# A change to a kernel

A Trainium2 kernel in raw Bass. Each change is traced through the code before it is run; then its result is given, and at the end why.

## The inputs

From the reference program:

~~~python
D_MODEL = 1024
BATCH = 1
SEQ = 256
DEPTH = 1
DEC_BATCH = 8
DEC_SEQ = 4
PAST_LEN = 2048
PAGE_SIZE = 128
D_MIX = D_MODEL
D_ATTN = D_MIX // 2
D_SSM = D_MIX - D_ATTN
HEAD_DIM = 64
N_HEADS = D_ATTN // HEAD_DIM
N_KV_HEADS = 2
GQA_GROUP = N_HEADS // N_KV_HEADS
WINDOW = 128
SSM_GROUP = 16
N_SSM_GROUPS = D_SSM // SSM_GROUP
SSM_STATE = 64
N_EXPERTS = 32
TOP_K = 4
D_FF = D_MODEL
SWIGLU_LIMIT = 7.0
SWIGLU_ALPHA = 1.702
MOE_BLOCK = 128
RMS_EPS = 1e-6
NEG_INF = -1e30
D_KV = N_KV_HEADS * HEAD_DIM
D_IN_PROJ = D_ATTN + 2 * D_KV + D_SSM
kernel_name = 'hymba_swa_sink_s5_moe_step'
~~~

The reference program's inputs, by name, type and shape:

~~~text
x_prompt: float32 [1, 256, 1024]
x_sample: float32 [8, 4, 1024]
cache_k: float32 [1, 8, 128, 2, 64]
cache_v: float32 [1, 8, 128, 2, 64]
state_ssm_re: float32 [1, 8, 32, 64]
state_ssm_im: float32 [1, 8, 32, 64]
norm_mix_g: float32 [1, 1024]
w_in: float32 [1, 1024, 1280]
q_norm_g: float32 [1, 64]
k_norm_g: float32 [1, 64]
attn_sinks: float32 [1, 8]
ssm_lambda_re: float32 [1, 32, 64]
ssm_lambda_im: float32 [1, 32, 64]
ssm_b_re: float32 [1, 32, 64, 16]
ssm_b_im: float32 [1, 32, 64, 16]
ssm_c_re: float32 [1, 32, 16, 64]
ssm_c_im: float32 [1, 32, 16, 64]
ssm_d: float32 [1, 32, 16]
ssm_log_dt: float32 [1, 32]
w_glu: float32 [1, 512, 1024]
b_glu: float32 [1, 1024]
attn_out_norm_g: float32 [1, 512]
ssm_out_norm_g: float32 [1, 512]
w_out: float32 [1, 1024, 1024]
norm_ffn_g: float32 [1, 1024]
w_router: float32 [1, 1024, 32]
b_router: float32 [1, 32]
w_gate_up: float32 [1, 32, 1024, 2048]
b_gate_up: float32 [1, 32, 2048]
w_down: float32 [1, 32, 1024, 1024]
b_down: float32 [1, 32, 1024]
~~~

## The kernel

This version passes the check below. Parts that the changes do not touch are left out, as marked.

~~~python
import numpy as np
import concourse.bass as bass
from concourse import mybir
F32 = mybir.dt.float32
I32 = mybir.dt.int32
U32 = mybir.dt.uint32
ALU = mybir.AluOpType
ACT = mybir.ActivationFunctionType
AX = mybir.AxisListType
P = 128
D = 1024
KT = D // P
# ... lines 13 to 17 left out
CT = DS // P
HD = 64
NG, SG, SS = 32, 16, 64
ST = NG * SS // P
# ... lines 22 to 42 left out
L = 4
# ... lines 44 to 48 left out
ROUND_MAGIC = 1.5 * 2.0 ** 23
LOG_EXP_SET = 6
GELU_C = float(np.sqrt(2 / np.pi))
C_GMIX, C_GFFN, C_GQ, C_GK, C_GATT, C_GSSM, C_BA, C_BG, C_D, C_SINK, C_BR = np.cumsum(
    [0, 8, 8, 1, 1, 4, 4, 4, 4, 4, 10]).tolist()
N_COLS = C_BR + NE
def build(nc, a):
    base = nc.sbuf_base
    base += -base % 32
    marks = {"at": base}
    def sb(name, shape, at, dt=F32):
        t = nc.alloc_sbuf_tensor_at(name, [P] + list(shape), dt, offset=base + at)
        return t
    def sz(*shape):
        return int(np.prod(shape)) * 4
    GU, DN = 0, 65536
    REST = 131072
    gu_ring = [sb(f"gu_ring{k}", [2 * D], GU + k * 8192) for k in range(8)]
    dn_ring = [sb(f"dn_ring{k}", [2, D], DN + k * 8192) for k in range(8)]
    w_in = sb("w_in", [10, KT, P], GU)
    s_p0 = sb("s_p0", [8, P], GU)
    s_p1 = sb("s_p1", [8, 2 * P], GU + 4096)
    pT = sb("pT", [42 * P], GU + 16384)
    sq_a = sb("sq_a", [CT, T], GU)
    s_s = sb("s_s", [2, SAMPLE_KEYS], GU + 40960)
    E = sb("E", [2, ST, PC], GU + 49408)
    yT = sb("yT", [CT, T], GU + 49408)
    uN = sb("uN", [CT, L, NC], GU + 49408)
    kT = sb("kT", [T], GU + 57600)
    vT = sb("vT", [T], GU + 58752)
    v_tok = sb("v_tok", [3, P], GU + 59904)
    q_s = sb("q_s", [CT * NSAMP], GU + 61440)
    p_tab = sb("p_tab", [2, ST, 3], GU + 61952)
    e_tab = sb("e_tab", [2, ST, 9], GU + 62464)
    f_tab = sb("f_tab", [2, ST, 8], GU + 63616)
    V = sb("V", [ST, 2, L + 1, 32], DN)
    W1c = sb("W1c", [L, 2, CT, P], DN + 20480)
    Tz = sb("Tz", [ST, P], DN + 20480)
    G_rot = sb("G_rot", [8, 2, NC], DN + 28672)
    a_h0 = sb("a_h0", [ST, 2, NB], DN + 33280)
    d_sel = sb("d_sel", [CT, 32], DN + 34304)
    c_sel = sb("c_sel", [32], DN + 34816)
    W1 = sb("W1", [4, 2, CT, P], DN + 36864)
    w_glu = sb("w_glu", [CT, D], DN + 36864)
    cacheK = sb("cacheK", [NB, WIN], DN + 53248)
    cacheV = sb("cacheV", [NB, P], DN + 57344)
    bT = sb("bT", [2, CT, P], DN + 61440)
    o = REST
    xT = sb("xT", [KT, T], o); o += 9216
    XG = o
    xg = sb("xg", [KT, T], o)
    r_scan = sb("r_scan", [ST, 2, NC], o); o += 9216
    W16 = o; o += 16384
    Hin = r_scan
    w_out = sb("w_out", [CT, D], W16)
# ... lines 104 to 109 stand in the diff
    xsq = sb("xsq", [KT, T], QQ)
    uT = sb("uT", [CT, T], o)
    U4 = sb("U4", [4, CT, NC], o); o += 4608
    WK = o
    p1 = sb("p1", [2, T], o); p2 = sb("p2", [2, T], o + 2304)
    v_rot = sb("v_rot", [2, T], o + 4608)
    g_rot = [sb(f"g_rot{b}", [2, T], o + 6912 + b * 2304) for b in range(2)]
    b_raw = sb("b_raw", [2, CT, P], WK)
    bb_tmp = sb("bb_tmp", [2, CT, P], WK + 4096)
    c1 = sb("c1", [8, 2, PC], WK)
    c2 = sb("c2", [8, 2, PC], WK + 4096)
    w_rot = sb("w_rot", [8, 2, NC], WK + 8192)
    vv = sb("vv", [5, T], WK + 8192)
    t1 = sb("t1", [2, ST, 4], WK + 13952)
    t2 = sb("t2", [2, ST, 4], WK + 14464)
    o += 14976
    ident = sb("ident", [P], o); o += 512
    ones = sb("ones", [P], o); o += 512
    block_ones = sb("block_ones", [P], o); o += 512
    tri = sb("tri", [P], o); o += 512
    scan_pat = sb("scan_pat", [T], o)
    gT_s = sb("gT_s", [T], o); o += 1152
    iota = sb("iota", [P], o); o += 512
    CTB = o
    cT = sb("cT", [2, ST, 32], o)
    mask_p = sb("mask_p", [2 * P], o)
    mask_s = sb("mask_s", [SAMPLE_KEYS], o + 1024); o += 6144
    cols = sb("cols", [N_COLS], o); o += 352
    h0 = sb("h0", [ST, 2, NB], o); o += 1024
    h_last = sb("h_last", [ST, 2, NB + 1], o); o += 1152
    st_mx = sb("st_mx", [24], o); st_neg = sb("st_neg", [18], o + 96)
    st_sum = sb("st_sum", [18], o + 192); st_snk = sb("st_snk", [18], o + 288); o += 384
    mag = sb("mag", [ST], o); o += 64
    mag4 = sb("mag4", [ST], o); o += 64
    a_st = sb("a_st", [2, ST], o); o += 128
    a_four = sb("a_four", [2, ST], o); o += 128
    flag = sb("flag", [8], o, I32); o += 32
    b_gu = sb("b_gu", [NE * 16], o); o += 2048
    goh_s = sb("goh_s", [3, P], o)
    b_dn = sb("b_dn", [NE * KT], o); o += 1024
    w_r = sb("w_r", [KT, NE], o); o += 1024
    assert base + o <= nc.sbuf_usable_end, (base + o, nc.sbuf_usable_end)
    par = sb("par", [3, NPAR], W16)
    par_t = [sb(f"par_t{k}", [NPAR], W16 + 3 * sz(NPAR) + k * sz(NPAR)) for k in range(11)]
    x2sq = sb("x2sq", [4, T], WK)
    lgT = sb("lgT", [T], WK + 9600)
    sumT = sb("sumT", [T], WK + 10752)
    fold = sb("fold", [NE], WK + 13952)
    o = W16
    x_tok = [sb(f"x_tok{t}", [D], o + 4096 * t) for t in range(3)]; o += 12288
    gath = sb("gath", [HALF], o); o += 2048
    xe = sb("xe", [4, 2, SLOTS], o); o += 2048
    ye = sb("ye", [HALF], o); o += 2048
    th = sb("th", [4, 2, SLOTS], o); o += 2048
    hT = sb("hT", [4, 2, SLOTS], o); o += 2048
# ... lines 165 to 214 left out
    banks = nc.alloc_psum_tensor("banks", [P, 8 * 512], F32)
    pb = [banks[:, 512 * k:512 * k + 512] for k in range(8)]
# ... lines 217 to 219 left out
    def S(name):
        if name not in sems:
            sems[name] = nc.alloc_semaphore(name)
        return sems[name]
    x_in = [S(f"x_in{h}") for h in range(2)]
    for n in ("par_in cols_in b_in ones_in const_in c_in mask_in cache_in wglu_in wout_in "
# ... lines 226 to 228 left out
              "par_dve par_act w1c_ready v_zero_ready v_power bt_turned bt_ready tz_zero k_ready kd_ready tz_ready "
# ... lines 230 to 251 left out
        order[who] += 1
        ins.then_inc(S(who + "_order"), 1)
        eng.wait_ge(S(who + "_order"), order[who])
    def col(k, n=P):
        return cols[0:n, k:k + 1]
    def wide(ap, axis, n):
        shape = list(ap.shape)
        return ap.unsqueeze(axis).to_broadcast(shape[:axis] + [n] + shape[axis:])
    SCORES = [("p0", 0, 0), ("p0", 1, 0), ("p1", 0, 0), ("p1", 0, 1), ("p1", 1, 0), ("p1", 1, 1),
              ("s", 0, 0), ("s", 0, 1), ("n", 0, 0), ("s", 1, 0), ("s", 1, 1), ("n", 1, 0)]
    TURNS = [("p0", 0, 0), ("p0", 1, 0), ("p1", 0, 0), ("p1", 0, 1), ("p1", 1, 0), ("p1", 1, 1),
             ("s", 0, 0), ("s", 0, 1), ("n", 0, 0), ("s", 1, 0), ("s", 1, 1), ("n", 1, 0)]
    PT_AT, at = [], 0
    for kind, _, _ in TURNS:
        PT_AT.append(at)
        at += 1 if kind == "n" else 4
    assert at == 42
    def load_gu(sp, x, k):
        sp.dma_start(gu_ring[k][:], a["w_gu"][bass.ds(x, 1), k].rearrange("o p f -> (o p) f")).then_inc(gu_in[k], 16)
    def load_dn(sp, x, c, j):
        k = 4 * j + c
        sp.dma_start(dn_ring[k][:], a["w_dn"][bass.ds(x, 1), c].rearrange("o p k f -> (o p) k f")).then_inc(dn_in[k], 16)
    def first_gu(sp, slots):
        for k in slots:
            sp.dma_start(gu_ring[k][:], a["w_gu"][0, k]).then_inc(gu_in[k], 16)
    def first_dn(sp, j):
        for c in range(4):
            sp.dma_start(dn_ring[4 * j + c][:], a["w_dn"][j, c]).then_inc(dn_in[4 * j + c], 16)
    def load_others(sp):
        regs = [sp.alloc_register(f"sp_at{k}") for k in range(3)]
        def expert_at(k, p):
            sp.reg_load(regs[k], ord_e[0:1, p:p + 1] if isinstance(p, int) else ord_e[0:1, bass.ds(p, 1)])
            return sp.snap(regs[k], min_val=0, max_val=NE - 1)
        def gu(x, p_before):
            for k in range(8):
                sp.wait_ge(S("gu_used"), p_before * 8 + (k + 1))
                load_gu(sp, x, k)
        sp.wait_ge(S("order_ready"), 1)
        def dn(x, p_before, j):
            for c in range(4):
                sp.wait_ge(S("dn_used"), p_before * 4 + (c + 1))
                load_dn(sp, x, c, j)
        with sp.Fori(0, PAIRS - 2) as i:
            x = [expert_at(k, i * 2 + (k + 1)) for k in range(3)]
            gu(x[0], i * 2)
            dn(x[1], i * 2, 0)
            gu(x[1], i * 2 + 1)
            dn(x[2], i * 2 + 1, 1)
        x = [expert_at(k, NE - 3 + k) for k in range(3)]
        gu(x[0], NE - 4)
        dn(x[1], NE - 4, 0)
        gu(x[1], NE - 3)
        gu(x[2], NE - 2)
        dn(x[2], NE - 3, 1)
    def vsq(c):
# ... lines 307 to 316 stand in the diff
            S("y_ready"), 1)
    def gelu_tmp(c):
        return qT[:, c]
    def gelu_square(act, c):
        if c == 0:
            act.wait_ge(S("y_ready"), 16)
        nc.scalar.activation(gelu_tmp(c), yT[:, c], ACT.Square).then_inc(S("ysq_ready"), 1)
    def gelu_tanh(act, c):
        act.wait_ge(S("y_poly"), c + 1)
        nc.scalar.activation(gelu_tmp(c), gelu_tmp(c), ACT.Tanh, scale=GELU_C).then_inc(S("tanh_ready"), 1)
    block = nc.Block()
    block.__enter__()
    @block.sync
    def _(sp):
        for h in range(2):
            sp.dma_start(xT[:, 4 * h:4 * h + 4, :], a["xT"][:, 4 * h:4 * h + 4, :]).then_inc(x_in[h], 16)
        for c in range(CT):
            sp.dma_start(w_in[:, c], a["w_in"][:, c]).then_inc(wu_in[c], 16)
        for c in range(3):
            sp.dma_start(w_in[:, 4 + 2 * c:6 + 2 * c], a["w_in"][:, 4 + 2 * c:6 + 2 * c]).then_inc(wq_in[c], 16)
        sp.dma_start(cacheK[:], a["cacheK"]).then_inc(S("cache_in"), 16)
        sp.dma_start(cacheV[:], a["cacheV"]).then_inc(S("cache_in"), 16)
        sp.dma_start(w_r[:], a["w_r"]).then_inc(S("late_in"), 16)
        sp.dma_start(b_gu[:], a["b_gu"]).then_inc(S("late_in"), 16)
        sp.dma_start(b_dn[:], a["b_dn"]).then_inc(S("late_in"), 16)
        for d in range(L):
            tau = L - 1 - d
            sp.wait_ge(S("w1c_ready"), d + 1)
            for j in range(4):
                sp.dma_start(W1[32 * tau:32 * tau + 32, j], W1c[32 * j:32 * j + 32, d]).then_inc(S("w1_in"), 16)
        sp.wait_ge(S("v_zero_ready"), 2)
        sp.dma_start(mask_p[:], a["mask_p"]).then_inc(S("mask_in"), 16)
        sp.dma_start(mask_s[:], a["mask_s"]).then_inc(S("mask_in"), 16)
        sp.dma_start(w_out[:], a["w_out"][:, 0:CT]).then_inc(S("wout_in"), 16)
        sp.wait_ge(S("qk_ready"), 2)
        sp.wait_ge(S("v_tok_ready"), 3)
        sp.wait_ge(S("v_ready"), 1)
        sp.dma_start(a["new_k"][:], kT[:, P:T]).then_inc(S("out_done"), 16)
        sp.dma_start(a["new_v"][:], vT[:, P:T]).then_inc(S("out_done"), 16)
# ... lines 356 to 361 stand in the diff
        first_gu(sp, range(0, 6))
        sp.wait_ge(S("y_done"), 4)
        sp.wait_ge(S("hlast_ready"), 2)
        first_dn(sp, 0)
        sp.wait_ge(S("outA_done"), KT)
        sp.dma_start(w_out[:], a["w_out"][:, CT:2 * CT]).then_inc(S("wout_in"), 16)
        sp.wait_ge(S("glu_done"), 8)
        sp.wait_ge(S("out_done"), 64)
        first_gu(sp, range(6, 8))
        first_dn(sp, 1)
        sp.wait_ge(S("sn_ready"), CT)
        sp.dma_start(entries[:], a["entries"]).then_inc(S("late_in"), 16)
        load_others(sp)
        sp.wait_ge(S("list_ready"), 1)
        items = sp.value_load(flag[0:1, 0:1], min_val=0, max_val=ITEMS)
        n = sp.alloc_register("sp_items")
        x_reg = sp.alloc_register("sp_expert")
        sp.reg_load(n, flag[0:1, 0:1])
        with sp.If_cmp(n, 0, "IS_GT"):
            with sp.Fori(0, n) as j:
                sp.reg_load(x_reg, list_e[0:1, bass.ds(j, 1)])
                x = sp.snap(x_reg, min_val=0, max_val=NE - 1)
                for k in range(8):
                    sp.wait_ge(S("gu_used"), j * 8 + (8 * (NE - 1) + k + 1))
                    load_gu(sp, x, k)
                for c in range(4):
                    sp.wait_ge(S("dn_used"), j * 4 + (4 * (NE - 1) + c + 1))
                    load_dn(sp, x, c, 0)
        for k, c in enumerate((0, 2, 1, 3)):
            sp.wait_ge(S("acc_done"), items * 4 + (4 * NE + k + 1))
            sp.dma_start(a["y"][:, c::4], xT[:, c::4]).then_inc(S("out_done"), 16)
        sp.wait_ge(S("out_done"), 16 * 8)
    @block.tensor
    def _(pe):
        def mm(out, lhsT, rhs, start, stop, **kw):
            return nc.tensor.matmul(out, lhsT, rhs, start=start, stop=stop, **kw)
        pe.wait_ge(S("ones_in"), 16)
        for k in range(KT):
            pe.wait_ge(S("xsq_ready"), k + 1)
            last = mm(pb[4][:, 0:T], ones[:], xsq[:, k], k == 0, k == KT - 1)
        last.then_inc(S("sum_ready"), 1)
        pe.wait_ge(S("xg_ready"), KT)
        for c in range(CT):
            pe.wait_ge(wu_in[c], 16)
            for k in range(KT):
                last = mm(pb[c][:, 0:T], w_in[:, c, k], xg[:, k], k == 0, k == KT - 1)
            last.then_inc(S("u_proj"), 1)
        SUM_BANK = (7, 4, 7, 4, 7)
        def head_sums(i):
            pe.wait_ge(S("sq_ready"), i + 1)
            if i == 1:
                pe.wait_ge(S("ms_ready"), 1)
            if i >= 2:
                pe.wait_ge(S("vs_ready"), i - 1)
            mm(pb[SUM_BANK[i]][:, 0:T], block_ones[:], qsq[:], True, True).then_inc(S("qk_sum"), 1)
# ... lines 417 to 450 left out
        def kernels():
# ... lines 452 to 460 left out
            last.then_inc(S("k_ready"), 1)
        def outputs(j):
            for q in range(CT):
                t = 4 * q + j
                out = pb[j][:, q * NC:(q + 1) * NC]
                mm(out, Tz[:, t], U4[:, j, q], True, False)
# ... lines 467 to 506 left out
                elif kind == "p1":
                    src = s_p1[:, 4 * kv + i, part * P:(part + 1) * P]
                elif kind == "s":
                    src = s_s[:, kv, (4 * part + i) * WIN:(4 * part + i + 1) * WIN]
                else:
                    src = s_s[:, kv, NB * WIN:]
                m = src.shape[1]
                last = pe.transpose(bank[0:m, i * P:(i + 1) * P], src, ident[:])
            last.then_inc(S("pt_turned"), 1)
        def values(n):
            bank = pb[5 + n % 2]
            pe.wait_ge(S("pt_ready"), 12)
            if n == 2:
                pe.wait_ge(S("a_part_ready"), 1)
            for kv in range(2):
                out = bank[HD * kv:HD * kv + HD, :]
                d = slice(HD * kv, HD * kv + HD)
                at = [PT_AT[k] * P for k, u in enumerate(TURNS) if u[1] == kv]
                if n == 0:
                    last = mm(out, v_tok[:, 0, d], pT[:, at[0]:at[0] + 512], True, True, tile_position=(0, HD * kv))
                elif n == 1:
                    for b in range(2):
                        last = mm(out, v_tok[:, b, d], pT[:, at[1 + b]:at[1 + b] + 512], b == 0, b == 1,
                                  tile_position=(0, HD * kv))
                else:
                    pe.wait_ge(S("cache_in"), 32)
                    for b in range(NB):
                        f = at[3 + b // 4] + (b % 4) * P
                        mm(out[:, 0:P], cacheV[:, b, d], pT[:, f:f + P], b == 0, False, tile_position=(0, HD * kv))
                    last = mm(out[:, 0:P], v_tok[0:NSAMP, 2, d], pT[0:NSAMP, at[5]:at[5] + P], False, True,
                              tile_position=(0, HD * kv))
            last.then_inc(S("pv_ready"), 1)
        turn_b(0)
        pe.wait_ge(S("v_ready"), 1)
        pe.wait_ge(S("vs_ready"), 5)
        for t, (f, n) in enumerate(TT):
            pe.transpose(pb[7][0:n, t * P:(t + 1) * P], vT[:, f:f + n], ident[:]).then_inc(S("v_turned"), 1)
        turn_b(1)
        for n in range(6):
            score(n)
        kernels()
        inputs(0)
        for n in range(6, 12):
            score(n)
        for n in range(6):
            turn(n)
        inputs(1)
        for n in range(6, 12):
            turn(n)
        for n in range(3):
            values(n)
        def out_a(m):
            if m >= 4:
                pe.wait_ge(S("xmid_ready"), m - 3)
            for k in range(CT):
# ... lines 562 to 568 stand in the diff
        pe.wait_ge(S("hin_ready"), 2)
        outputs(0)
        pe.wait_ge(S("asq_ready"), 4)
        mm(pb[3][:, 0:T], ones[:], sq_a[:, 0], True, True).then_inc(S("asum_ready"), 1)
        outputs(1)
        outputs(2)
        pe.wait_ge(S("av_ready"), 1)
        outputs(3)
        for m in range(1, KT):
            out_a(m)
        pe.wait_ge(S("wglu_in"), 16)
        for n in range(2 * CT):
            m = n // 2 + CT * (n % 2)
            if n >= 4:
                pe.wait_ge(S("ga_ready" if n % 2 == 0 else "th_glu"), n // 2 - 1)
            for k in range(CT):
                if n == 0:
                    pe.wait_ge(S("gelu_ready"), k + 1)
                last = mm(pb[n % 4][:, 0:T], w_glu[:, k, m * P:(m + 1) * P], yT[:, k], k == 0, k == CT - 1)
            last.then_inc(S("glu_done"), 1)
        pe.wait_ge(S("xmid_ready"), KT)
        for c in range(CT - 1):
            pe.wait_ge(S("ssq_ready"), c + 1)
            mm(pb[4][:, 0:T], ones[:], vsq(c), c == 0, False)
        pe.wait_ge(S("late_in"), 48)
        pe.wait_ge(S("xmid_ready"), KT)
        for i in range(2):
            for q in range(4):
                last = mm(pb[6][NE * q:NE * q + NE, i * P:(i + 1) * P],
                          b_dn[:].rearrange("p (e k) -> p k e", k=KT)[:, 2 * q + i], ident[:], True, True,
                          tile_position=(0, NE * q))
        last.then_inc(S("bdn_turned"), 1)
        def router_part(h):
            def square(q):
                pe.wait_ge(S("x2sq_ready"), 4 * h + q + 1)
                return mm(pb[4][NE * q:NE * q + NE, 0:T], ones[:, 0:NE], x2sq[:, q], h == 0, h == 1,
                          tile_position=(0, NE * q))
            def logit(q):
                k, g = 4 * h + q, (q + 1) % 4
                pe.wait_ge(S("xn_ready"), k + 1)
                return mm(pb[7][NE * g:NE * g + NE, 0:T], w_r[:, k], xg[:, k], h == 0, h == 1, tile_position=(0, NE * g))
            if h == 0:
                pe.wait_ge(S("sv_ready"), 1)
            for q in range(3):
                square(q)
            for q in range(3):
                logit(q)
            square(3).then_inc(S("x2sum_ready"), 1)
            last = logit(3)
            if h == 1:
                last.then_inc(S("logits_ready"), 1)
        pe.wait_ge(S("sn_ready"), CT)
        pe.wait_ge(S("wout_in"), 32)
        for m in range(KT):
            if m >= 4:
# ... lines 624 to 877 left out
    def _(act):
        A = nc.scalar.activation
# ... lines 880 to 911 left out
        A(V[:, :, 0, 0], cT[:, 0], ACT.Copy).then_inc(S("v_zero_ready"), 1)
        A(V[:, :, 1, 0], cT[:, 1], ACT.Copy, scale=-1.0).then_inc(S("v_zero_ready"), 1)
        def head_sum(i):
            act.wait_ge(S("qk_sum"), i + 1)
            A(vv[:, i], pb[(7, 4, 7, 4, 7)[i]][:, 0:T], ACT.Copy, scale=1 / HD).then_inc(S("vs_ready"), 1)
        def place_inputs(j):
            act.wait_ge(S("un_ready"), CT)
            rows = slice(32 * j, 32 * j + 32)
            for tau in range(L):
                A(U4[32 * tau:32 * tau + 32, j], uN[rows, :, tau], ACT.Copy).then_inc(S("u_ready"), 1)
        for i in range(5):
            act.wait_ge(S("proj_done"), i + 1)
            bank = pb[5 + i % 2][:, 0:T]
            if i:
                act.wait_ge(S("qk_sum"), i)
            A(qsq[:], bank, ACT.Square).then_inc(S("sq_ready"), 1)
            A(qT[:, i] if i < 4 else kT[:], bank, ACT.Copy, scale=col(C_GQ if i < 4 else C_GK)).then_inc(
                S("proj_free"), 1)
            if i:
                head_sum(i - 1)
        head_sum(4)
        def place_b(x):
            act.wait_ge(S("bt_turned"), x + 1)
            A(bT[:, x].rearrange("p q c -> p (q c)"), pb[4][:], ACT.Copy).then_inc(S("bt_ready"), 1)
        place_b(0)
        rsqrt(vv[:], vv[:], vv[:], [("vv_ready", 1)], "rq_ready")
        place_b(1)
        for j in range(4):
            place_inputs(j)
        act.wait_ge(S("qk_ready"), 1)
        A(q_s[:].rearrange("p (i q) -> p i q", i=CT), qT[:, :, NP:T], ACT.Copy).then_inc(S("qs_ready"), 1)
        act.wait_ge(S("const_in"), 96)
        act.wait_ge(S("mag4_ready"), 1)
        act.wait_ge(S("proj_done"), 6)
        for t in range(ST):
            last = A(r_scan[:, t], wide(scan_pat[:, 0:T:L], 1, 2), ACT.Copy, scale=mag4[:, t:t + 1])
        last.then_inc(S("r_scan_ready"), 1)
        def softmax_part(n):
            if n == 0:
                pieces = [(s_p0[:, i], i) for i in range(8)]
            elif n == 1:
                pieces = [(s_p1[:, i], 8 + i) for i in range(8)]
            else:
                pieces = [(s_s[:, n - 2], 14 + n)]
            act.wait_ge(S("neg_ready"), 1 if n < 2 else 2)
            for k, (ap, i) in enumerate(pieces):
                last = A(ap, ap, ACT.Exp, bias=st_neg[:, i:i + 1], accum_out=st_sum[:, i:i + 1])
            last.then_inc(S("exp_done"), 1)
        def weights(n):
            if n == 0:
                pieces = [(s_p0[:, i], i) for i in range(8)]
            elif n == 1:
                pieces = [(s_p1[:, i], 8 + i) for i in range(8)]
            else:
                pieces = [(s_s[:, n - 2], 14 + n)]
            act.wait_ge(S("sum_inv"), 1 if n < 2 else 2)
            for ap, i in pieces:
                last = A(ap, ap, ACT.Copy, scale=st_sum[:, i:i + 1])
            last.then_inc(S("p_ready"), 1)
        def sink_part(cols_of):
            A(st_snk[:, cols_of], st_snk[:, cols_of], ACT.Exp).then_inc(S("exp_done"), 1)
        def place_weights(n):
            act.wait_ge(S("pt_turned"), n + 1)
            kind = TURNS[n][0]
            rows, width = (NSAMP, P) if kind == "n" else (P, 512)
            A(pT[0:rows, PT_AT[n] * P:PT_AT[n] * P + width], pb[5 + n % 2][0:rows, 0:width], ACT.Copy).then_inc(
                S("pt_ready"), 1)
# ... lines 979 to 989 stand in the diff
        softmax_part(3)
        sink_part(slice(16, 18))
        for n in range(6):
            place_weights(n)
        weights(2)
        weights(3)
        for n in range(6, 12):
            place_weights(n)
        for n in range(3):
            act.wait_ge(S("pv_ready"), n + 1)
            w = P if n < 2 else NSAMP
            rows = pb[5 + n % 2][:, 0:4 * w].rearrange("p (i q) -> p i q", i=4)
            if n < 2:
                A(sq_a[:, :, n * P:n * P + w], rows, ACT.Square).then_inc(S("asq_ready"), 1)
            for i in range(CT):
                last = A(aT[:, i, n * P:n * P + w], rows[:, i], ACT.Copy, scale=col(C_GATT + i))
            last.then_inc(S("a_part_ready"), 1)
            if n == 2:
                A(sq_a[:, :, n * P:n * P + w], rows, ACT.Square).then_inc(S("asq_ready"), 1)
        for j in range(4):
            act.wait_ge(S("y_done"), j + 1)
            for t in range(2):
                y_piece(A, j, t, ACT.Copy)
            if j == 0:
                rsqrt(v_rot[:, 0], v_rot[:, 0], v_rot[:, 0], [("av_ready", 1)], "ar_ready")
        for c in range(CT):
            gelu_square(act, c)
        for c in range(CT):
            gelu_tanh(act, c)
        for c in range(CT):
            act.wait_ge(S("glu_done"), 2 * c + 1)
            if c >= 2:
                act.wait_ge(S("s_ready"), c - 1)
            A(v_glu(0, c), pb[(2 * c) % 4][:, 0:T], ACT.Identity, scale=0.5, bias=col(C_BA + c)).then_inc(S("ga_ready"), 1)
            act.wait_ge(S("glu_done"), 2 * c + 2)
            A(v_glu(1, c), pb[(2 * c + 1) % 4][:, 0:T], ACT.Tanh, scale=0.25, bias=col(C_BG + c)).then_inc(S("th_glu"), 1)
            if c:
                act.wait_ge(S("s_ready"), c)
                A(vsq(c - 1), uT[:, c - 1], ACT.Square).then_inc(S("ssq_ready"), 1)
        load_log_exp()
        act.wait_ge(S("s_ready"), CT)
        A(vsq(CT - 1), uT[:, CT - 1], ACT.Square).then_inc(S("ssq_ready"), 1)
        rsqrt(v_rot[:, 0], v_rot[:, 0], v_rot[:, 0], [("sv_ready", 1)], "sr_ready")
        for k in range(KT):
            act.wait_ge(S("x2_ready"), k + 1)
            if k == 4:
                act.wait_ge(S("x2sum_ready"), 1)
            if k == 0:
                act.wait_ge(S("sn_ready"), CT)
            A(x2sq[:, k % 4], xT[:, k], ACT.Square).then_inc(S("x2sq_ready"), 1)
        act.wait_ge(S("x2sum_ready"), 2)
        A(sumT[:], pb[4][:, 0:T], ACT.Copy).then_inc(S("r2sum_ready"), 1)
        rsqrt(rt[0:MT], rt[0:MT], rt[0:MT], [("x2v_ready", 2)], "rt_ready")
        act.wait_ge(S("bdn_turned"), 1)
        A(bdnT[:], pb[6][:, 0:2 * P], ACT.Copy).then_inc(S("bdnT_ready"), 1)
        XB = (0, 1, 2, 3, 6, 7)
        act.wait_ge(S("outB_done"), KT)
        for u in range(6):
            act.wait_ge(S("xtok_turned"), u + 1)
            if u == 0:
                act.wait_ge(S("rt_ready"), 1)
            A(x_tok[u // 2][0:MT, (u % 2) * HALF:(u % 2 + 1) * HALF], pb[XB[u]][0:MT, :], ACT.Copy,
              scale=rt[0:MT, u // 2:u // 2 + 1]).then_inc(S("xtok_ready"), 1)
            if u == 3:
                act.wait_ge(S("top_ready"), 1)
                A(ex4[0:MT], ex4[0:MT], ACT.Exp).then_inc(S("exp4_done"), 1)
        def act_gathered(g):
            act.wait_ge(S("gathered"), g + 1)
            A(gath[:], pb[5][:], ACT.Copy).then_inc(S("gath_ready"), 1)
        def act_turned(g):
            act.wait_ge(S("xe_turned"), g + 1)
            A(xe[:].rearrange("p c h s -> p (c h s)"), pb[6][:], ACT.Copy).then_inc(S("xe_ready"), 1)
        def act_gates(b):
            act.wait_ge(S("g_turned"), b + 1)
            A(gT[:], pb[7][:, 0:T], ACT.Copy).then_inc(S("gT_ready"), 1)
        def act_gate(e):
            act.wait_ge(S("g_acc"), e + 1)
            A(raw[:, 0], pb[0][:], ACT.Copy).then_inc(S("g_copied"), 1)
# ... lines 1068 to 1070 left out
        def act_result(p):
            act.wait_ge(S("dn_used"), p * 4 + 4)
            A(ye[:], pb[4][:], ACT.Copy, scale=0.5).then_inc(S("ye_ready"), 1)
        def act_gathered_s(g):
            act.wait_ge(S("gather_s"), g * 2 + 1)
            A(gath_s[:], pb[7][:, 0:2 * P], ACT.Copy).then_inc(S("copied_s"), 1)
        def act_turned_s(g):
            act.wait_ge(S("gather_s"), g * 2 + 2)
            A(xe_s[:].rearrange("p c q s -> p (c q s)"), pb[7][:, 2 * P:4 * P], ACT.Copy).then_inc(S("copied_s"), 1)
        def act_gates_s(s):
            act.wait_ge(S("g_turned_s"), s + 1)
            A(gT_s[:], pb[6][:, 0:T], ACT.Copy).then_inc(S("gT_s_ready"), 1)
        def act_raw_s(p):
            act.wait_ge(S("gu_used"), p * 8 + 8)
            A(raw_s[:], pb[5][:], ACT.Copy).then_inc(S("raw_s_ready"), 1)
# ... lines 1086 to 1088 left out
        def act_result_s(p):
            act.wait_ge(S("dn_used"), p * 4 + 4)
            A(ye_s[:], pb[7][:, 0:2 * P], ACT.Copy, scale=0.5).then_inc(S("ye_s_ready"), 1)
# ... lines 1092 to 1153 left out
    def _(dve):
        X = nc.vector
# ... lines 1156 to 1171 left out
        link(X.scalar_tensor_tensor(out=ta, in0=tb, scalar=-TWO_PI_HI, in1=ta, op0=ALU.mult, op1=ALU.add))
        link(X.scalar_tensor_tensor(out=ta, in0=tb, scalar=-TWO_PI_LO, in1=ta, op0=ALU.mult, op1=ALU.add))
# ... lines 1174 to 1186 left out
        X.scalar_tensor_tensor(out=ta, in0=are, scalar=-1.0, in1=l_re, op0=ALU.add, op1=ALU.mult)
        X.scalar_tensor_tensor(out=ang, in0=are, scalar=-1.0, in1=l_im, op0=ALU.add, op1=ALU.mult)
# ... lines 1189 to 1264 left out
            dve.wait_ge(S("const_in"), 96)
            X.tensor_tensor(o1, h0[:], wide(wide(a_four[:, 0], 2, 2), 3, NB), ALU.mult)
            link(X.tensor_tensor(o2, h0[:], wide(wide(a_four[:, 1], 2, 2), 3, NB), ALU.mult))
            X.tensor_tensor(a_h0[:, :, 0], o1[:, :, 0], o2[:, :, 1], ALU.subtract)
            link(X.tensor_tensor(a_h0[:, :, 1], o1[:, :, 1], o2[:, :, 0], ALU.add))
        def angle_table():
            dve.wait_ge(S("u_ready"), 16)
            def grid8(ap):
                return ap.rearrange("p t (a b) -> p t a b", a=8)
            def slow(x):
                return wide(f_tab[:, x], 3, 8)
            def fast(x):
                return wide(e_tab[:, x, :, 0:8], 2, 8)
            o1 = grid8(c1[:].rearrange("p t x c -> p (t x) c"))
            o2 = grid8(c2[:].rearrange("p t x c -> p (t x) c"))
            X.tensor_tensor(grid8(E[:, 0]), slow(0), fast(0), ALU.mult)
            X.tensor_tensor(o1, slow(1), fast(1), ALU.mult)
            X.tensor_tensor(grid8(E[:, 1]), slow(1), fast(0), ALU.mult)
            link(X.tensor_tensor(o2, slow(0), fast(1), ALU.mult))
            X.tensor_tensor(grid8(E[:, 0]), grid8(E[:, 0]), o1, ALU.subtract)
            link(X.tensor_tensor(grid8(E[:, 1]), grid8(E[:, 1]), o2, ALU.add))
        def recur(half):
            tiles = slice(8 * half, 8 * half + 8)
            x = four.rearrange("p (t f) -> p t f", t=8)[:, :, 0:2 * NC].rearrange("p t (x c) -> p t x c", x=2)
            cos, sin = wide(E[:, 0, tiles], 2, 2), wide(E[:, 1, tiles], 2, 2)
            dve.wait_ge(S("x_ready"), half + 1)
            if half:
                dve.wait_ge(S("hlast_ready"), 1)
            X.tensor_tensor(c1[:], x[:, :, :, 0:PC], cos, ALU.mult)
            X.tensor_tensor(c2[:], x[:, :, :, 0:PC], sin, ALU.mult)
            X.tensor_tensor(w_rot[:, :, :, PC:NC], x[:, :, :, PC:NC], a_h0[:, tiles], ALU.add).then_inc(S("x_free"), 1)
            dve.wait_ge(S("x_free"), half + 1)
            X.tensor_tensor(w_rot[:, :, 0, 0:PC], c1[:, :, 0], c2[:, :, 1], ALU.add)
            link(X.tensor_tensor(w_rot[:, :, 1, 0:PC], c1[:, :, 1], c2[:, :, 0], ALU.subtract))
            if half == 0:
                dve.wait_ge(S("r_scan_ready"), 1)
            link(X.tensor_tensor_scan(G_rot[:].rearrange("p t x c -> p (t x c)"),
                                      r_scan[:, tiles].rearrange("p t x c -> p (t x c)"),
                                      w_rot[:].rearrange("p t x c -> p (t x c)"), 0.0, ALU.mult, ALU.add))
            if half == 0:
                weight_sums(6, slice(16, 18))
            g = G_rot[:, :, :, 0:PC]
            X.tensor_tensor(c1[:], g, cos, ALU.mult)
            link(X.tensor_tensor(c2[:], g, sin, ALU.mult))
            m, e = PC - 1, slice(PC - 1, PC)
            X.tensor_copy(Hin[:, tiles, :, PC:NC], h0[:, tiles])
            X.tensor_tensor(Hin[:, tiles, 0, 1:PC], c1[:, :, 0, 0:m], c2[:, :, 1, 0:m], ALU.subtract)
            X.tensor_tensor(Hin[:, tiles, 1, 1:PC], c1[:, :, 1, 0:m], c2[:, :, 0, 0:m], ALU.add).then_inc(S("hin_ready"), 1)
            X.tensor_tensor(h_last[:, tiles, 0, 0:1], c1[:, :, 0, e], c2[:, :, 1, e], ALU.subtract)
            X.tensor_tensor(h_last[:, tiles, 1, 0:1], c1[:, :, 1, e], c2[:, :, 0, e], ALU.add)
            X.tensor_copy(h_last[:, tiles, :, 1:NB + 1], G_rot[:, :, :, PC:NC]).then_inc(S("hlast_ready"), 1)
        def skip_selector():
            dve.wait_ge(S("w1_in"), 16 * 4 * L)
            link(X.tensor_reduce(c_sel[:], ident[:].rearrange("p (j c) -> p c j", j=4), AX.X, ALU.add))
            link(X.tensor_tensor(d_sel[:], wide(cols[:, C_D:C_D + CT], 2, 32), wide(c_sel[:], 1, CT), ALU.mult))
# ... lines 1320 to 1332 stand in the diff
            X.reciprocal(st_sum[:, part], st_sum[:, part]).then_inc(S("sum_inv"), 1)
        def masked_scores(n):
            kind, kv, part = SCORES[n]
            bank = pb[5 + n % 2]
            dve.wait_ge(S("score_ready"), n + 1)
            if n == 0:
                dve.wait_ge(S("mask_in"), 32)
            sc = HD ** -0.5
            if kind == "p0":
                ops = [(s_p0[:, 4 * kv + i], bank[:, i * P:(i + 1) * P], mask_p[:, P:2 * P], 4 * kv + i) for i in range(4)]
            elif kind == "p1":
                ops = [(s_p1[:, 4 * kv + 2 * part + i], bank[:, i * 2 * P:(i + 1) * 2 * P], mask_p[:],
                        8 + 4 * kv + 2 * part + i) for i in range(2)]
            elif kind == "s":
                f = part * 512
                ops = [(s_s[:, kv, f:f + 512], bank[:], mask_s[:, f:f + 512], 16 + 3 * kv + part)]
            else:
                ops = [(s_s[:, kv, NB * WIN:], bank[:, 0:NSAMP], mask_s[:, NB * WIN:], 18 + 3 * kv)]
            for out, ps, mask, k in ops:
                last = X.tensor_tensor_reduce(out, ps, mask, sc, -3e38, ALU.add, ALU.max, st_mx[:, k:k + 1])
            last.then_inc(S("score_used"), 1)
        def maxima_prompt():
            sink8 = cols[:, C_SINK:C_SINK + 8]
            dve.wait_ge(S("score_used"), 6)
            X.tensor_tensor(st_neg[:, 0:8], st_mx[:, 0:8], sink8, ALU.max)
            link(X.tensor_tensor(st_neg[:, 8:16], st_mx[:, 8:16], sink8, ALU.max))
            X.tensor_tensor(st_snk[:, 0:8], sink8, st_neg[:, 0:8], ALU.subtract)
            link(X.tensor_tensor(st_snk[:, 8:16], sink8, st_neg[:, 8:16], ALU.subtract))
            X.tensor_scalar(st_neg[:, 0:16], st_neg[:, 0:16], -1.0, None, ALU.mult).then_inc(S("neg_ready"), 1)
        def maxima_sample():
            sink2 = cols[:, C_SINK + 8:C_SINK + 10]
            dve.wait_ge(S("score_used"), 12)
            link(X.tensor_reduce(st_mx[:, 22:24], st_mx[:, 16:22].rearrange("p (k j) -> p k j", k=2), AX.X, ALU.max))
            link(X.tensor_tensor(st_neg[:, 16:18], st_mx[:, 22:24], sink2, ALU.max))
            link(X.tensor_tensor(st_snk[:, 16:18], sink2, st_neg[:, 16:18], ALU.subtract))
            X.tensor_scalar(st_neg[:, 16:18], st_neg[:, 16:18], -1.0, None, ALU.mult).then_inc(S("neg_ready"), 1)
        def norm_finish(bank, dst, n, eps, ready, signal):
            dve.wait_ge(S(ready), 1)
            X.tensor_scalar(dst, pb[bank][:, 0:T], 1 / n, eps, ALU.mult, ALU.add).then_inc(S(signal), 1)
        def gelu_poly(c):
            dve.wait_ge(S("ysq_ready"), c + 1)
            link(X.tensor_scalar(gelu_tmp(c), gelu_tmp(c), 0.044715, 1.0, ALU.mult, ALU.add))
            X.tensor_tensor(gelu_tmp(c), gelu_tmp(c), yT[:, c], ALU.mult).then_inc(S("y_poly"), 1)
        def gelu_end(c):
            dve.wait_ge(S("tanh_ready"), c + 1)
            X.scalar_tensor_tensor(out=yT[:, c], in0=gelu_tmp(c), scalar=1.0, in1=yT[:, c], op0=ALU.add,
                                   op1=ALU.mult).then_inc(S("gelu_ready"), 1)
        def xmid(m):
            dve.wait_ge(S("outA_done"), m + 1)
            if m:
                dve.wait_ge(S("xmid_ready"), m)
            link(X.tensor_tensor(v_rot[:, 1], pb[4 + m % 4][:, 0:T], v_rot[:, 0], ALU.mult))
            X.tensor_tensor(xT[:, m], xT[:, m], v_rot[:, 1], ALU.add).then_inc(S("xmid_ready"), 1)
        dve.wait_ge(S("proj_done"), 6)
        X.tensor_tensor(vT[:], pb[6][:, 0:T], r_mix[:], ALU.mult).then_inc(S("v_ready"), 1)
        dve.wait_ge(S("rq_ready"), 1)
        X.tensor_tensor(qT[:], qT[:], vv[:, 0:CT], ALU.mult).then_inc(S("qk_ready"), 1)
        X.tensor_tensor(kT[:], kT[:], vv[:, CT], ALU.mult).then_inc(S("qk_ready"), 1)
        powers(p_tab, 0, 1, 1)
        powers(p_tab, 1, 1, 1)
        start_tables()
        dve.wait_ge(S("v_turned"), 3)
        for t, (f, n) in enumerate(TT):
            X.tensor_copy(v_tok[0:n, t], pb[7][0:n, t * P:(t + 1) * P]).then_inc(S("v_tok_ready"), 1)
        for n in range(6):
            masked_scores(n)
            if n == 0:
                powers(e_tab, 1, 1, 1)
            if n == 1:
                powers(e_tab, 1, 2, 2)
            if n == 2:
                powers(e_tab, 1, 4, 4)
        maxima_prompt()
        middle_tables()
        powers(f_tab, 1, 1, 1)
        powers(f_tab, 1, 2, 2)
        powers(f_tab, 1, 4, 3)
        sample_start()
        skip_selector()
        skip_term()
        angle_table()
        for n in range(6, 12):
            masked_scores(n)
# ... lines 1416 to 1422 stand in the diff
        dve.wait_ge(S("asq_ready"), 3)
        X.tensor_tensor(sq_a[:, 0], sq_a[:, 0], sq_a[:, 1], ALU.add)
        link(X.tensor_tensor(sq_a[:, 2], sq_a[:, 2], sq_a[:, 3], ALU.add))
        X.tensor_tensor(sq_a[:, 0], sq_a[:, 0], sq_a[:, 2], ALU.add).then_inc(S("asq_ready"), 1)
        for j in range(4):
            dve.wait_ge(S("y_done"), j + 1)
            for t in range(2, 4):
                y_piece(X.tensor_copy, j, t)
            if j == 0:
                norm_finish(3, v_rot[:, 0], DS, EPS, "asum_ready", "av_ready")
        dve.wait_ge(S("ar_ready"), 1)
        xmid(0)
        for c in range(CT):
            gelu_poly(c)
        for c in range(CT):
            gelu_end(c)
        for m in range(1, KT):
            xmid(m)
        for c in range(CT):
            dve.wait_ge(S("ga_ready"), c + 1)
            dve.wait_ge(S("th_glu"), c + 1)
            X.scalar_tensor_tensor(out=uT[:, c], in0=v_glu(1, c), scalar=1.0, in1=v_glu(0, c), op0=ALU.add,
                                   op1=ALU.mult).then_inc(S("s_ready"), 1)
            dve.wait_ge(S("s_ready"), c + 1)
            X.tensor_scalar(aT[:, c], uT[:, c], col(C_GSSM + c), None, ALU.mult).then_inc(S("sn_ready"), 1)
        norm_finish(4, v_rot[:, 0], DS, 4 * EPS, "ssum_ready", "sv_ready")
        X.tensor_reduce(fold[:], ident[:].rearrange("p (j c) -> p c j", j=4), AX.X, ALU.add)
        X.memset(pos[:], -1.0)
        X.memset(list_f[:], 0.0)
        X.memset(list_shift[:], 0.0)
        X.memset(one_row[:], 1.0)
        X.tensor_copy(iota2[:, 0], iota[:, 0:SLOTS])
        r = 2
        X.tensor_copy(rank_at[:, 0:2], iota[:, 0:2])
        for kind in ("many", "mid", "few"):
            at = [p for p in range(2, NE) if KINDS[p] == kind]
            while at:
                step = at[1] - at[0] if len(at) > 1 else 1
                n = next((m for m in range(1, len(at)) if at[m] != at[0] + m * step), len(at))
                X.tensor_copy(rank_at[:, at[0]:at[n - 1] + 1:step], iota[:, r:r + n])
                at, r = at[n:], r + n
        link(X.tensor_copy(iota2[:, 1], iota[:, 0:SLOTS]))
        dve.wait_ge(S("sr_ready"), 1)
        dve.wait_ge(S("xmid_ready"), KT)
        for m in range(KT):
            dve.wait_ge(S("outB_done"), m + 1)
            link(X.tensor_tensor(v_rot[:, 1], pb[m % 4][:, 0:T], v_rot[:, 0], ALU.mult))
            X.tensor_tensor(xT[:, m], xT[:, m], v_rot[:, 1], ALU.add).then_inc(S("x2_ready"), 1)
            dve.wait_ge(S("x2_ready"), m + 1)
            X.tensor_scalar(xg[:, m], xT[:, m], col(C_GFFN + m), None, ALU.mult).then_inc(S("xn_ready"), 1)
        M = slice(0, MT)
        dve.wait_ge(S("logits_ready"), 1)
        X.tensor_copy(lgT[:], pb[7][:, 0:T]).then_inc(S("x2v_ready"), 1)
        dve.wait_ge(S("logits_ready"), 2)
        X.tensor_scalar(rt[M], pb[4][M, 0:3], 1 / D, EPS, ALU.mult, ALU.add).then_inc(S("x2v_ready"), 1)
# ... lines 1478 to 1504 left out
        link(X.scalar_tensor_tensor(out=Q, in0=pb[4][M, 0:3 * NE].rearrange("p (t e) -> p t e", t=3), scalar=1.0,
                                    in1=sel[M], op0=ALU.add, op1=ALU.mult))
# ... lines 1507 to 1583 left out
        link(X.scalar_tensor_tensor(out=key[:], in0=cnt[:], scalar=float(SLOTS), in1=ids, op0=ALU.mult, op1=ALU.subtract))
# ... lines 1585 to 1694 left out
    def _(pool):
# ... lines 1696 to 1698 left out
        G.memset(Tz[:], 0.0).then_inc(S("tz_zero"), 1)
# ... lines 1700 to 1803 left out
~~~

## The check

Each version is built for the chip and then run in the instruction-level simulator with its race detector on. The run must end, and the outputs must be finite and agree with the reference within bounds. A version can fail by a data race, a semaphore race, a deadlock, NaN or inf, wrong values, a read of memory that it has not written, or a refusal by the build. The simulator fills memory that was never written with NaN and refuses most reads of bytes that still belong to an earlier tile.

## Change 1, to the kernel above

~~~diff
--- before.py
+++ after.py
@@ -104,6 +104,7 @@
     QQ = o
     qT = sb("qT", [CT, T], o); o += 4608
     aT = sb("aT", [CT, T], o)
+    taps = sb("taps", [CT, P], o)
     ms = sb("ms", [T], o)
     r_mix = sb("r_mix", [T], o + 1152)
     qsq = sb("qsq", [T], o + 2304); o += 4608
@@ -307,10 +308,10 @@
         return (p1, p2)[c // 2][:, c % 2]
     def v_glu(x, c):
         return g_rot[c % 2][:, x]
-    def toeplitz_block(copy, j, tau, *how):
+    def toeplitz_block(sp, j, tau):
         n = P - 32 * tau
-        copy(Tz[32 * tau:32 * tau + 32].rearrange("p (q j) c -> p q j c", j=4)[:, :, j, 32 * tau:],
-             pb[7][32 * j:32 * j + 32].rearrange("p (q c) -> p q c", q=CT)[:, :, 0:n], *how).then_inc(S("tz_ready"), 1)
+        sp.dma_start(Tz[32 * tau:32 * tau + 32].rearrange("p (q j) c -> p q j c", j=4)[:, :, j, 32 * tau:],
+                     taps[32 * j:32 * j + 32, :, 0:n]).then_inc(S("tz_ready"), 16)
     def y_piece(copy, j, t, *how):
         rows = slice(32 * t, 32 * t + 32)
         copy(yT[32 * j:32 * j + 32, :, t:T:L], pb[j][rows, 0:CT * NC].rearrange("p (q c) -> p q c", q=CT), *how).then_inc(
@@ -356,6 +357,11 @@
         sp.wait_ge(S("cache_in"), 32)
         sp.dma_start(a["roll_k"][:], cacheK[:, :, NS:WIN]).then_inc(S("out_done"), 16)
         sp.dma_start(a["roll_v"][:], cacheV[NS:WIN]).then_inc(S("out_done"), 16)
+        sp.wait_ge(S("kd_ready"), 2)
+        sp.wait_ge(S("tz_zero"), 1)
+        for j in range(4):
+            for tau in range(4):
+                toeplitz_block(sp, j, tau)
         sp.wait_ge(S("x_ready"), 2)
         sp.dma_start(w_glu[:], a["w_glu"]).then_inc(S("wglu_in"), 16)
         sp.wait_ge(S("asum_ready"), 1)
@@ -562,7 +568,7 @@
                 last = mm(pb[4 + m % 4][:, 0:T], w_out[:, k, m * P:(m + 1) * P], aT[:, k], k == 0, k == CT - 1)
             last.then_inc(S("outA_done"), 1)
         pe.wait_ge(S("wout_in"), 16)
-        pe.wait_ge(S("tz_ready"), 16)
+        pe.wait_ge(S("tz_ready"), 16 * 16)
         pe.wait_ge(S("a_part_ready"), 3)
         out_a(0)
         pe.wait_ge(S("x_free"), 2)
@@ -979,11 +985,8 @@
         softmax_part(0)
         softmax_part(1)
         sink_part(slice(0, 16))
-        act.wait_ge(S("kd_ready"), 1)
-        act.wait_ge(S("tz_zero"), 1)
-        for j in range(2):
-            for tau in range(4):
-                toeplitz_block(A, j, tau, ACT.Copy)
+        act.wait_ge(S("k_ready"), 1)
+        A(taps[:, :, 32:P], pb[7].rearrange("p (q c) -> p q c", q=CT)[:, :, 32:P], ACT.Copy).then_inc(S("kd_ready"), 1)
         weights(0)
         weights(1)
         softmax_part(2)
@@ -1320,13 +1323,7 @@
         def skip_term():
             dve.wait_ge(S("k_ready"), 1)
             now = pb[7].rearrange("p (q c) -> p q c", q=CT)[:, :, 0:32]
-            X.tensor_tensor(now, now, d_sel[:], ALU.add).then_inc(S("kd_ready"), 1)
-        def toeplitz():
-            dve.wait_ge(S("kd_ready"), 1)
-            dve.wait_ge(S("tz_zero"), 1)
-            for j in range(2, 4):
-                for tau in range(4):
-                    toeplitz_block(X.tensor_copy, j, tau)
+            X.tensor_tensor(taps[:, :, 0:32], now, d_sel[:], ALU.add).then_inc(S("kd_ready"), 1)
         def weight_sums(done, part):
             dve.wait_ge(S("exp_done"), done)
             link(X.tensor_tensor(st_sum[:, part], st_sum[:, part], st_snk[:, part], ALU.add))
@@ -1416,7 +1413,6 @@
             if n == 8:
                 weight_sums(3, slice(0, 16))
         maxima_sample()
-        toeplitz()
         recur(0)
         recur(1)
         dve.wait_ge(S("hlast_ready"), 2)
~~~

### Trace

1. The hunks in order.
- Allocation: `taps` [CT, P] at the offset where `aT` and `ms` start.
- `toeplitz_block`: PSUM-to-`Tz` copies become `sp.dma_start` from `taps` into `Tz`, with `tz_ready` rising by 16 each.
- SP: waits `kd_ready` 2 and `tz_zero` 1, then 16 DMAs.
- PE: `tz_ready` threshold goes from 16 to 256.
- ACT: eight Toeplitz copies go; one copy `pb[7]` columns 32:P to `taps` enters, waiting `k_ready` 1 and raising `kd_ready`.
- DVE: `skip_term` writes `taps[:, :, 0:32]` instead of `pb[7]`; `toeplitz()` and its call go.

2. Bytes of `taps`. T*4 is 1152 bytes (from `r_mix` at `o + 1152`), so T = 288. `taps` takes 4*128*4 = 2048 bytes from `o`. The same bytes hold `ms` (0..1152), the first 896 bytes of `r_mix` (1152..2304), `aT[:, 0]` (0..1152) and most of `aT[:, 1]`. `qsq` at 2304 lies beyond. `o` does not move, so total space is unchanged.

3. Do earlier users of those bytes finish before `taps` is written? The printed reader of `r_mix` is DVE's `vT` product, which raises `v_ready`. PE waits `v_ready` 1 before the `vT` transposes, ahead of `kernels()`, which raises `k_ready`. Both new writers wait `k_ready` 1, so that read is behind them. The lines that write `ms` and `r_mix` are left out; PE waits `ms_ready` and `vs_ready` before then. `xsq` over the same bytes is consumed by PE sums before the projections. Nothing printed shows a clash on this side.

4. DMA shape and contents. For j=0, tau=0: n=128; the destination is `Tz[0:32]` viewed as [32, 4, 4, 128] with index j, giving [32, 4, 128]; the source is `taps[0:32, :, 0:128]`, the same shape. For j=1, tau=2: n=64, destination rows 64:96, columns 64:128, source rows 32:64, columns 0:64. For j=3, tau=3: n=32, rows 96:128 from 96:128, columns 96:128. The last dim is contiguous and partitions come from dim 0. Both sides are SBUF, so DMA is legal. Every column is produced: 0:32 by DVE and 32:128 by ACT. The mapping equals the old one.

5. Counts. Sixteen DMAs at 16 make 256, and `pe.wait_ge(S("tz_ready"), 16 * 16)` needs all of them. The DMA page of the Trainium skill warns about partial sums of shared semaphores, but this threshold is the full total, so no early completion can satisfy it. `kd_ready` reaches 2 from one ACT and one DVE increment, and SP waits for both. `tz_zero` orders the memset of `Tz` before the DMAs.

6. Can SP stall for ever? SP reaches the wait after the mask loads, `qk_ready`, `v_tok_ready` and the cache rolls. `kd_ready` needs ACT past `softmax_part(1)` and `sink_part`, and DVE past `skip_selector`, whose `w1_in` DMAs SP issued earlier. PE's first six scores and `kernels()` need no later SP DMA in the printed lines. SP then waits `x_ready` 2, raised by PE without a printed need for `tz_ready`. No cycle appears.

7. The new neighbours on bank 7. ACT does `act.wait_ge(S("k_ready"), 1)` and then reads `pb[7]` columns 32:P on all 128 partitions. DVE does `dve.wait_ge(S("k_ready"), 1)` and reads `now`, `pb[7]` columns 0:32, also on all partitions. Is one behind the other? ACT no longer waits for `kd_ready`, and DVE's `skip_term` waits only for `k_ready` there. ACT has passed `neg_ready` 1, which DVE raises in `maxima_prompt` before `skip_term`, but that places nothing about `skip_term` itself. The two reads may coincide. The PSUM page states that ScalarE and VectorE reading the same bank and quadrant at once collide, disjoint columns and read against read included. The removed code waited on `kd_ready` and then gave ACT j 0..1 (partitions 0..63) and DVE j 2..3 (64..127), different quadrants. That separation has gone: an unordered bank conflict.

8. The end of `taps`' life. The DMAs read `taps` up to their completion, which `tz_ready` reports. The next writer of these bytes is ACT: `A(aT[:, i, n * P:n * P + w], rows[:, i], ACT.Copy, ...)`. For n=0, i=0 it writes bytes 0..512, for i=1 bytes 1152..1664, both inside `taps`. What precedes it? ACT waits `pv_ready` 1. PE raises that in `values(0)` after `pt_ready` 12, and `pt_ready` comes from ACT's own `place_weights`, fed by `pt_turned`, `p_ready` and the DVE sums. None of these printed waits includes `tz_ready`.

9. Could PE's wait close this? `pe.wait_ge(S("tz_ready"), 16 * 16)` stands after `for n in range(3): values(n)`, so `pv_ready` 1, 2 and 3 are raised before it. It is followed by `pe.wait_ge(S("a_part_ready"), 3)`, meaning ACT writes all of `aT` without needing PE past that wait. SP waits for no DMA completion on ACT's behalf. Thus the `aT` write and the sixteen reads of `taps` have no ordering edge. Probable timing leaves room between them, but elapsed time is not an order, and a late DMA would place attention values in `Tz`.

10. Remaining places. `Tz` spans DN+20480..28672 and `G_rot` starts at 28672, so `recur` does not touch it. `first_dn(sp, 0)` waits `y_done` 4, downstream of PE's `tz_ready` wait. PE's later write of `pb[7]`, in `out_a(3)`, comes after `tz_ready`, which implies both `kd_ready` increments and so both reads. `skip_term`'s operands, one PSUM and one SBUF input with an SBUF output, are legal. Bodies of `inputs`, `score` and `turn` are partly left out and not relied on.

11. Weighing. Two faults of one kind stand: ACT and DVE on PSUM bank 7 with no order, met first in time, and ACT's `aT` write over `taps` while SP's DMAs may still read it, missing an edge on every schedule. The forecast is a report from the race detector before any value comparison. Wrong values would be second, if the detector let both go.

Verdict before the run: it fails with a data race (chance of passing: 4 in 100).

### Result

The version failed with a data race.

~~~text
PsumBankConflict: PSUM bank conflict (core 0): DVE READ(banks) and the earlier Activation READ(banks) both use PSUM bank 7, partitions 0-31, and nothing orders them: the earlier instruction is Activation instruction #100 and engine DVE is only synchronized with Activation instructions through #49.
Prior Instruction I-3375 : ACT Activation wait:S[k_ready]>=1 out=[dt.float32@taps_99_set+32:[[512, 128], [128, 4], [1, 96]]] in=[dt.float32@banks_set+3616:[[4096, 128], [128, 4], [1, 96]], 0, 1, 0] func=ActivationFunctionType.Copy  update:S[kd_ready]++1
Current Instruction I-4098 : DVE TensorTensor wait:S[k_ready]>=1 out=[dt.float32@taps_99_set:[[512, 128], [128, 4], [1, 32]]] in=[dt.float32@banks_set+3584:[[4096, 128], [128, 4], [1, 32]], dt.float32@d_sel_86_set:[[128, 128], [1, 128]]] op=AluOpType.add  update:S[kd_ready]++1
~~~

## Trying a fix

Step 7 found it: DVE's I-4098 and ACT's I-3375 both wait only `k_ready` and read bank 7, partitions 0-31 here; DVE knows ACT through #49, not #100. ACT needs `kd_ready` 1. Steps 8 and 9's missing `tz_ready` edge before `aT` is mended too.

~~~diff
--- before.py
+++ after.py
@@ -986,5 +986,5 @@
         softmax_part(1)
         sink_part(slice(0, 16))
-        act.wait_ge(S("k_ready"), 1)
+        act.wait_ge(S("kd_ready"), 1)
         A(taps[:, :, 32:P], pb[7].rearrange("p (q c) -> p q c", q=CT)[:, :, 32:P], ACT.Copy).then_inc(S("kd_ready"), 1)
         weights(0)
@@ -1001,4 +1001,6 @@
         for n in range(3):
             act.wait_ge(S("pv_ready"), n + 1)
+            if n == 0:
+                act.wait_ge(S("tz_ready"), 16 * 16)
             w = P if n < 2 else NSAMP
             rows = pb[5 + n % 2][:, 0:4 * w].rearrange("p (i q) -> p i q", i=4)
~~~

ACT raises `kd_ready` only after its wait, so count 1 can only be DVE's and the bank reads are ordered; SP still sees 2. The full 256 on `tz_ready` ends every read of `taps` before `aT` is written. SP's sixteen DMAs need nothing ACT does later, so no cycle appears. The remaining risk is a hidden fault in left-out uses of `ms`, `r_mix` or bank 7, which likely finish earlier. A pass is expected. Chance of passing: 85 in 100.

The patched version passed the check.

The run confirms that the two waits together pass the check; the patched version was not run on a chip. `kd_ready` cures the bank fault, but no run had that wait without the `tz_ready` wait, so the need for the second rests on the code. Given up: ACT's copy beside DVE's add, and any `aT` write before the sixteen DMAs end. The forecast's remark on earlier users of `ms` and `r_mix` is a guess at left-out lines, as it says.

## Why change 1 failed

The rule comes from the PSUM page of the Trainium skill: two engines on one bank and quadrant must be ordered, even read against read on disjoint columns. Before the change, ACT's `kd_ready` wait put its reads behind `skip_term`, and the later copies by ACT and DVE kept to different partition halves.

On a chip the page measures such read pairs raising `PSUM_COLLISION` and mostly returning wrong data when they overlap; without a wait, overlap is possible (not run).

The trace in hindsight. The trace's forecast was right. Step 7 decided it, and the message confirms its pair. The second fault, in steps 8 and 9, was not reported in the failing run; the printed lines support it, and the patched version does not have it, since ACT waits for `tz_ready` at 256 before the `aT` copies.

Step 3 rests on left-out lines for `ms` and `r_mix`; step 6 leans on `kernels()`, partly left out, and on `score` and `inputs`, whose bodies are not printed at all, though step 10 calls them partly left out and not relied on. The passing run, which keeps the same SP order, shows no deadlock in the simulator.

To carry over. When a change moves work on a PSUM bank between engines, check that semaphore waits order any two of TensorE, ScalarE and VectorE there, or that the two use different quadrants or different banks; disjoint columns and read-only access do not help. When a DMA source shares bytes with a later tensor, look for a wait on the DMA's full count before the overwrite, on the writing engine or on one that it waits for.
